# A change to a kernel

A Trainium2 kernel in raw Bass. Each change is traced through the code before it is run; then its result is given, and at the end why.

## The inputs

From the reference program:

~~~python
D_MODEL = 1024
BATCH = 1
SEQ = 256
DEPTH = 1
CHUNK = 64
Q_BLOCK = 128
TOKEN_BLOCK = 128
EPS = 1e-6
SB_HEADS = 8
SB_HEAD_DIM = 64
SB_WIDTH = SB_HEADS * SB_HEAD_DIM
MLA_HEADS = 8
MLA_NOPE_DIM = 64
MLA_ROPE_DIM = 32
MLA_QK_DIM = MLA_NOPE_DIM + MLA_ROPE_DIM
MLA_V_DIM = 64
MLA_Q_RANK = 384
MLA_KV_RANK = 256
MLA_WIDTH = MLA_HEADS * MLA_V_DIM
ROPE_THETA = 10000.0
MIX_WIDTH = SB_WIDTH + MLA_WIDTH
IN_SPLITS = (SB_WIDTH, 2 * SB_WIDTH, 3 * SB_WIDTH,
             3 * SB_WIDTH + MLA_Q_RANK,
             3 * SB_WIDTH + MLA_Q_RANK + MLA_KV_RANK)
IN_PROJ_WIDTH = 3 * SB_WIDTH + MLA_Q_RANK + MLA_KV_RANK + MLA_ROPE_DIM
PEER_HEADS = 8
PEER_N_KEYS = 128
PEER_N_EXPERTS = PEER_N_KEYS * PEER_N_KEYS
PEER_KEY_DIM = 256
PEER_HALF_DIM = PEER_KEY_DIM // 2
PEER_TOPK = 16
DEPTH_2 = 2
GRID_W = 64
CTX_LEN = 256
FOURIER_WIDTH = D_MODEL // 4
FOURIER_GROUPS = 4
FOURIER_GROUP_DIM = FOURIER_WIDTH // FOURIER_GROUPS
DIFF_WIDTH = D_MODEL - FOURIER_WIDTH
def setup_inputs(seed=0):
    out = dict(first_inputs(seed))
    for name, value in second_inputs(seed + 1).items():
        if name != "x":
            out[name + "_2"] = value
    return out
def setup_inputs(seed=0):
    import zlib
    import numpy as np
    out = dict(_drawn_inputs(seed))
    spreads = {}
    factors = {'cq_norm': 5.559,
     'ckv_norm': 3.715,
     'q_norm': 4.879,
     'k_norm': 4.94,
     'sb_out_norm': 4.996,
     'mla_out_norm': 5.003,
     'ffn_norm': 8.0,
     'peer_w_q': 4.932,
     'peer_sub_keys': 4.917,
     'peer_u': 5.431,
     'peer_v': 4.919,
     'mix_norm_g_2': 2.792,
     'ev_lambda_q2_2': 8.0,
     'ev_lambda_k2_2': 8.0,
     'ev_subln_g_2': 25.98,
     'od_pw1_b_2': 43.292,
     'od_dw_b_2': 34.499,
     'od_ln_g_2': 91.336,
     'od_ln_b_2': 200.0,
     'od_pw2_b_2': 156.907,
     'ada_b_2': 3.474,
     'ffn_norm_g_2': 8.0,
     'ev_lambda_q1_2': 6.025,
     'ev_lambda_k1_2': 3.77}
    for name, (base, spread) in spreads.items():
        noise = np.random.default_rng([zlib.crc32(name.encode()), seed]).standard_normal(out[name].shape)
        drawn = base * np.exp(spread * noise) if base else spread * noise
        out[name] = __import__('jax').numpy.asarray(drawn.astype(out[name].dtype))
    for name, factor in factors.items():
        out[name] = (out[name] * factor).astype(out[name].dtype)
    return out
~~~

## The kernel

This version passes the check below. Parts that the changes do not touch are left out, as marked.

~~~python
from contextlib import ExitStack
import numpy as np
import concourse.bass as bass
from concourse import mybir
ALU = mybir.AluOpType
ACT = mybir.ActivationFunctionType
F32 = mybir.dt.float32
F32R = mybir.dt.float32r
I32 = mybir.dt.int32
U32 = mybir.dt.uint32
AX = mybir.AxisListType
P = 128
T = 256
TB = T // P
D = 1024
KC = D // P
EPS = 1e-6
H1 = 8
SBD = 64
# ... lines 20 to 24 left out
H2, VD = 6, 128
S2 = 2 * T
# ... lines 27 to 30 left out
PE_CONV = (3, 4, 5, 6, 7)
# ... lines 32 to 37 left out
NB = 4
LAMBDA_INIT = 0.2
FF_PEEL, FF_UNROLL, FF_LOOPS = 3, 4, 4
GB = 4
ROUND = 12582912.0
SB_ADA = 32
def ada_after(i, part):
    n = 4 * i + 2 * part
    return [("ada", n), ("ada", n + 1)] if n < SB_ADA else []
IN_ORDER = (6, 7, 8, 0, 1, 2, 3, 4, 5)
def plan_tiles():
# ... lines 49 to 57 left out
    t += [("eo", c) for c in range(8)]
    for layer in range(2):
        if layer:
            t += [("pw1", c) for c in range(16)] + [("pw2", c) for c in range(8)]
        for f in range(NF):
            t += [("a", layer, f), ("b", layer, f)]
            if f:
                t.append(("d", layer, f - 1))
        t.append(("d", layer, NF - 1))
    return t
def attention_rounds():
    for i in range(H1 + 4):
# ... lines 70 to 82 stand in the diff
        order += [("rep", c)] + ([("pw1", c + 3)] if c + 3 < KC else [])
        if c > PE_CONV[0]:
            order.append(("conv", c - 1))
    return order + [("rep", PE_CONV[-1]), ("conv", PE_CONV[-2]), ("mean", 0), ("conv", PE_CONV[-1])]
def plan_groups():
    uq, ukv = ([(what, tb, hf) for hf in range(2) for tb in range(TB)] for what in ("uq", "ukv"))
    g = [("lam",), ("norm", 0), ("in", 6), ("in", 7), ("in", 8), ("norm", 1), ("in", 0), ("norm", 2)]
    g += uq + [("in", 1)] + ukv + [("in", 2), ("in", 3), ("in", 4), ("in", 5)]
    for i, new, one, two_, three, four in attention_rounds():
        if three is not None:
            g.append(("pT", three))
        if new is not None:
            g.append(("z", new))
        if one is not None:
            g.append(("t", one))
        if new is not None:
            g.append(("qkT", new))
        if one is not None:
            g.append(("s", one))
        if i == H1 + 3:
            g.append(("norm", 3))
    g += [("norm", 4)] + [("wo", c) for c in range(4)]
    g += [("norm", 5)] + [("pq", c) for c in range(8)]
    g += [("ss", tb, q) for tb in range(TB) for q in range(4)]
    g += [("u", c) for c in range(UT // 2)]
    g += [("rt", 0), ("rt", 1)]
    g += [("u", c) for c in range(UT // 2, UT)]
    g += [("g", c) for c in range(T // GB)]
    g += [("vt", q) for q in range(4)]
    g += [("norm", 6)] + [("q", c) for c in range(3)] + [("f", 0), ("norm", 7)]
    g += [("fy", 0), ("fy", 1), ("fz", 0), ("fw", 0)]
# ... lines 114 to 125 stand in the diff
    g += [(what, c) for what, c in conv_order() if what != "rep"]
    g += [("norm", 10)] + [("pw2", c) for c in range(4)]
    g.append(("norm", 11))
    g += [(x, 1, f) for f in range(NF) for x in ("fa", "fb")]
    g.append(("norm", 12))
    return g
TILES = plan_tiles()
GROUPS = plan_groups()
TILE_NO = {name: n for n, name in enumerate(TILES)}
GROUP_NO = {name: n for n, name in enumerate(GROUPS)}
# ... lines 136 to 163 left out
PARAMS = [("attn_norm", 8), ("cq_norm", 3), ("ckv_norm", 2), ("sb_out_norm", 4), ("mla_out_norm", 4),
          ("ffn_norm", 8), ("ada_b", 96), ("mix_norm_g", 16), ("ffn_norm_g", 16), ("subln", 1),
          ("pw1_b", 16), ("dw_w", PE_CONV[0] * CONV), ("dw_p", len(PE_CONV) * TAPG * 4), ("dw_b", 8), ("ln_g", 8), ("ln_b", 8), ("pw2_b", 8),
          ("final_g", 8), ("cc", 16), ("lambdas", 4), ("q_norm", 96), ("k_norm", 96), ("fw", 128)]
CONSTS = [("ident", 128), ("ones", 128), ("iota", 128), ("ntri", 128), ("nones", 128),
# ... lines 169 to 176 left out
def build(nc, d):
    with ExitStack() as ctx:
        def sb(name, shape, dt=F32):
            return ctx.enter_context(nc.sbuf_tensor(name, shape, dt))
        def sem(name):
            return ctx.enter_context(nc.semaphore(name))
# ... lines 183 to 205 left out
        small = sb("small", [P, 64])
# ... lines 207 to 210 left out
        acc = [ctx.enter_context(nc.psum_tensor(f"acc{i}", [P, 512], F32)) for i in range(4)]
# ... lines 212 to 215 left out
        ident, ones, iota = con("ident"), con("ones"), con("iota")
        ntri, nones, mask = con("ntri"), con("nones"), con("mask")
        def cut(spec, base=0):
# ... lines 219 to 234 left out
        kpe = a1["kpe"].rearrange("p (b n) -> p b n", b=TB)
# ... lines 236 to 241 left out
        qt = a1["qt"].rearrange("p (b h e) -> p b h e", b=TB, h=H1)
        kt = a1["kt"].rearrange("p (b h e) -> p b h e", b=TB, h=H1)
        vt = a1["vt"].rearrange("p (b h e) -> p b h e", b=TB, h=H1)
# ... lines 245 to 251 left out
        sc = a2["sc"].rearrange("p (b m n) -> p b m n", b=TB, n=NKEY)
        cand = a2["cand"].rearrange("p (h n) -> p h n", h=PH)
        oh = a2["oh"].rearrange("p (n a) -> p n a", a=TOPK)
        a2r = cut([("s", 256), ("iu", 256), ("i", 256), ("b", 128), ("bu", 128), ("ab", 256), ("au", 256),
                   ("out", TB * 384)], base=J * T // 2 + 12288)
# ... lines 257 to 261 left out
        r_out = a2r["out"].rearrange("p (b q n) -> p b q n", b=TB, q=3)
# ... lines 263 to 266 left out
        a3_spec = ([("cst2", c2n), ("ctx", 2048), ("hc", 2048), ("kall", H2 * S2), ("vall", 4 * H2 * VD),
                  ("qf", H2 * T), ("rot", H2 * T), ("fT", 2 * T), ("Y", TB * 512), ("ZT", 2 * T),
                  ("E0", 2 * S2), ("E1", 2 * S2), ("aT", 4 * T), ("oT", H2 * T), ("osq", H2 * T),
                  ("orn", H2 * T), ("mix2", 2048), ("fs", 2 * T), ("fg", 2 * T)])
        a3, a3_at = cut(a3_spec), offsets(a3_spec)[0]
        hch, hcl = (nc.alloc_sbuf_tensor_at(name, [P, KC, T], F32R, offset=arena_at + 4 * a3_at[place][0])
                    for name, place in (("hch", "ctx"), ("hcl", "osq")))
        c2 = {k: a3["cst2"][:, a:b] for k, (a, b) in c2o.items()}
        ctxT = a3["ctx"].rearrange("p (c t) -> p c t", t=T)
        hc = a3["hc"].rearrange("p (c t) -> p c t", t=T)
        kall = a3["kall"].rearrange("p (h s) -> p h s", h=H2)
        vall = a3["vall"].rearrange("p (s n) -> p s n", s=4)
        qf = a3["qf"].rearrange("p (h t) -> p h t", h=H2)
        rot = a3["rot"].rearrange("p (h t) -> p h t", h=H2)
# ... lines 281 to 288 stand in the diff
        fg = a3["fg"].rearrange("p (b t) -> p b t", b=2)
        a4 = cut([("up", KC * UPW), ("cv", 2048), ("cv2", 2048), ("xc", 2048), ("sig", 512),
                  ("diag", len(PE_CONV) * TAPG * P), ("rep", 2 * 4 * REPW)], base=c2n + 4096)
        upad = a4["up"].rearrange("p (c n) -> p c n", c=KC)
        cv = a4["cv"].rearrange("p (c t) -> p c t", t=T)
        cv2 = a4["cv2"].rearrange("p (c t) -> p c t", t=T)
        xc = a4["xc"].rearrange("p (c t) -> p c t", t=T)
# ... lines 296 to 337 left out
        ada_used = sem("ada_used")
        rows_copied = sem("rows_copied")
        columns_made = sem("columns_made")
        ada_ready = sem("ada_ready")
        x_added = sem("x_added")
        v_by_act, v_by_dve = sem("v_by_act"), sem("v_by_dve")
        rotated = sem("rotated")
# ... lines 345 to 352 stand in the diff
        silued = sem("silued")
        final = sem("final")
        o_done, o_moved = sem("o_done"), sem("o_moved")
        mo_done, mo_moved = sem("mo_done"), sem("mo_moved")
        latent_weights = sem("latent_weights")
        gates = sem("gates")
        padded = sem("padded")
        diagonals = sem("diagonals")
# ... lines 361 to 366 left out
        def split_high(n, it=None, per=0):
# ... lines 368 to 372 left out
            nc.scalar.activation(wh[:, q % 2, :], ring[:, s, :], ACT.Copy).then_inc(high_ready, 1)
# ... lines 374 to 388 left out
        def full(eng, name):
            b = GROUP_NO[name] % NB
            if name in LAST_TILE:
                used(eng, LAST_TILE[name])
            else:
                eng.wait_ge(bank_full[b], bank_fills(name))
            return psr[b]
        def drains(ins, name):
            return ins.then_inc(bank_drained[GROUP_NO[name] % NB], 1)
        def drained(eng, name):
            b, u = use(GROUP_NO[name], NB)
            eng.wait_ge(bank_drained[b], u + 1)
# ... lines 401 to 408 left out
            def do(self, ins):
                ins.then_inc(self.s, 1)
                self.n += 1
                self.eng.wait_ge(self.s, self.n)
# ... lines 413 to 479 left out
        def _(pe):
            mm = nc.tensor.matmul
            g_at = [0]
            def bank(name):
                assert GROUPS[g_at[0]] == name, (GROUPS[g_at[0]], name)
                b, u = use(g_at[0], NB)
                g_at[0] += 1
                if u:
                    pe.wait_ge(bank_drained[b], u)
                return psr[b]
            def fills(ins, name):
                ins.then_inc(bank_full[GROUP_NO[name] % NB], 1)
# ... lines 492 to 576 left out
            def columns(pair):
                pe.wait_ge(rows_copied, pair + 1)
                for m in range(2):
                    n = 4 * pair + 2 * m
                    last = mm(acc[0][:, n:n + 2], rows[:, pair % 2, m * P:(m + 1) * P], con("sel"), start=True, stop=True,
                              skip_group_check=True)
# ... lines 583 to 628 left out
            def log_sums(hd):
                ps = bank(("t", hd))
                pe.wait_ge(fails, hd + 1)
# ... lines 632 to 639 left out
            for i, new, one, two_, three, four in attention_rounds():
# ... lines 641 to 676 left out
                if four is not None:
# ... lines 678 to 680 left out
                    outputs(acc[3], lambda tb: vt[:, tb, four, :], two["PT"][:, four % 2, :], four).then_inc(mo_done, 1)
# ... lines 682 to 733 left out
            def expert_out(it=None, first=False):
                for j in range(KC):
# ... lines 736 to 739 left out
                    def products(act_part, weights, start=False, stop=False):
                        for tb in range(TB):
                            for half in range(2):
                                last = mm(acc[2 * tb + half][:, :], act_part[:, j, tb * P:(tb + 1) * P],
                                          weights[:, w, half * 512:(half + 1) * 512], start=start, stop=stop,
                                          skip_group_check=True)
# ... lines 746 to 770 left out
            for tb in range(TB):
                ps = bank(("fy", tb))
                for n, m in enumerate(("dc", "ds")):
                    for c in range(2):
                        last = mm(ps[:, (2 * n + c) * P:(2 * n + c + 1) * P], fT[:, c, tb * P:(tb + 1) * P], c2[m],
                                  start=True, stop=True)
                fills(last, ("fy", tb))
            ps = bank(("fz", 0))
            drained(pe, ("fy", 0))
            drained(pe, ("fy", 1))
            for c in range(2):
                for n, m in enumerate(("ct", "nst")):
                    for tb in range(TB):
                        last = mm(ps[:, c * T:(c + 1) * T], Y[:, tb, (2 * n + c) * P:(2 * n + c + 1) * P],
                                  c2[m][:, tb * T:(tb + 1) * T], start=(n + tb == 0), stop=(n + tb == 2))
            fills(last, ("fz", 0))
            ps = bank(("fw", 0))
            drained(pe, ("fz", 0))
            fw = par("fw").rearrange("p (c n) -> p c n", c=2)
            for g in range(4):
                r, c = 64 * (g % 2), g // 2
                last = mm(ps[r:r + 64, c * T:(c + 1) * T], fw[r:r + 64, c, :], ZT[r:r + 64, c, :],
                          start=True, stop=True)
            fills(last, ("fw", 0))
# ... lines 795 to 797 left out
            banks = [(what, parts, bank((what, "B"))) for what, parts in (("v2", h_parts), ("vc", hc_parts))]
            split_tokens([TILE_NO["ev", m] for m in range(2)], 256,
                         [(ps[:, tb * T:(tb + 1) * T], what, parts, tb) for what, parts, ps in banks for tb in range(TB)])
            split_tokens([TILE_NO["ev", 2 + m] for m in range(4)], 512,
                         [(acc[2 * s + tb][:, :], (s, tb), parts, tb) for s, parts in enumerate((hc_parts, h_parts))
                          for tb in range(TB)])
            pe.wait_ge(rotated, 2)
            for what, i in diff_order():
                hd, tb = i // 2, i % 2
                if what == "s2":
                    for c in range(2):
                        ps = bank(("s2", i, c))
# ... lines 810 to 835 stand in the diff
                ps = bank(("eo", c))
                fills(features(ps, "eo", c, mix2), ("eo", c))
            def ffn(layer):
                per = 3 * FF_UNROLL
                def up(what, f, it, turn=None):
                    n = TILE_NO[what, layer, f]
                    b, ub = use(GROUP_NO["f" + what, layer, f], NB)
                    pe.wait_ge(bank_drained[b], at(it, 2 * FF_UNROLL, lambda g: g // NB, GROUP_NO["f" + what, layer, f]))
                    split_product(n, [(psr[b][:, 0:T], chunk(k), *h_parts(k)) for k in range(KC)], (0,), it=it, per=per, turn=turn)
                def down(f, it):
                    q = NF * layer + f
                    pe.wait_ge(fg_low, q + 1 if it is None else it * FF_UNROLL + (q + 1))
                    split_product(TILE_NO["d", layer, f],
                                  [(acc[c // 2][:, (c % 2) * T:(c % 2 + 1) * T], chunk(c), fgh[:, f % 2, :], fgl[:, f % 2, :])
# ... lines 850 to 862 left out
            def replicas(c):
                n = PE_CONV.index(c)
                drained(pe, ("pw1", c))
                for b in range(4):
                    if n:
                        pe.wait_ge(rep_moved, 4 * (n - 1) + b + 1)
                    for r in range(4):
                        last = mm(acc[b][32 * r:32 * r + 32, 0:REPW], ident[:, 32 * b:32 * b + 32],
                                  upad[:, c, r:r + REPW], start=True, stop=True, skip_group_check=True)
                    last.then_inc(rep_made, 1)
            def packed_conv(c):
                n = PE_CONV.index(c)
                ps = bank(("conv", c))
                pe.wait_ge(rep_moved, 4 * (n + 1))
                for k in range(TAPG):
                    for b in range(4):
                        last = mm(ps[32 * b:32 * b + 32, 0:T], diag[:, n, k, 32 * b:32 * b + 32],
                                  rep[:, n % 2, b, 4 * k:4 * k + T], start=(k == 0), stop=(k == TAPG - 1),
                                  skip_group_check=True)
                fills(last, ("conv", c))
# ... lines 883 to 909 left out
        def _(act):
            st = Steps(act, act_step)
            A = nc.scalar.activation
            def norm(k, src, n, waits, prev=None, piece_ready=None):
# ... lines 914 to 920 left out
                for q in range((n + 1) // 2):
# ... lines 922 to 924 left out
                    A(sq[:, c0 * T:c1 * T], src[:, c0:c1, :], ACT.Square).then_inc(squares, 1)
            def added(n, step=1):
                return lambda q: act.wait_ge(x_added, n + step * (q + 1))
            def rootof(k):
                drained(act, ("norm", k))
                A(rms[:, :], ms[:, :], ACT.Sqrt).then_inc(root, 1)
# ... lines 931 to 939 left out
            drains(A(small[:, 2:4], ps[:, 0:2], ACT.Exp), ("lam",))
            def h_highs(k, turn):
                for q in range(4):
# ... lines 943 to 946 left out
                    A(hh[:, 2 * q:2 * q + 2, :], h[:, 2 * q:2 * q + 2, :], ACT.Copy).then_inc(h_high, 1)
# ... lines 948 to 955 left out
            def latent_ready(what):
                for hf in range(2):
                    for tb in range(TB):
# ... lines 959 to 961 left out
                        else:
                            kv = ps[:, :].rearrange("p (h e) -> p h e", h=4)
                            A(kt[:, tb, 4 * hf:4 * hf + 4, 0:NOPE], kv[:, :, 0:NOPE], ACT.Copy).then_inc(act_step, 1)
                            st.n += 1
                            ins = A(vt[:, tb, 4 * hf:4 * hf + 4, :], kv[:, :, NOPE:2 * NOPE], ACT.Copy)
                        drains(ins, (what, tb, hf))
            def head_roots(n):
                act.wait_ge(head_ms, n + 1)
                A(small[:, 24 + 16 * n:40 + 16 * n], small[:, 8:24], ACT.Sqrt).then_inc(head_root, 1)
            def copy_rows(tiles):
                if tiles:
# ... lines 973 to 977 left out
                    A(rows[:, pair % 2, :], a[:, 0:2 * P], ACT.Copy).then_inc(rows_copied, 1)
            h_highs(0, 0)
            for c in IN_ORDER:
# ... lines 981 to 992 left out
                elif c == 7:
                    A(cq[:, 2, :], ps[:, 0:T], ACT.Copy).then_inc(act_step, 1)
                    st.n += 1
                    ins = A(ckv[:, 0, :], ps[:, T:2 * T], ACT.Copy)
                else:
                    A(ckv[:, 1, :], ps[:, 0:T], ACT.Copy).then_inc(act_step, 1)
                    st.n += 1
                    ins = A(kpe[:, :, :], ps[:, T:T + 64].rearrange("p (b n) -> p b n", b=TB), ACT.Copy)
                drains(ins, ("in", c))
# ... lines 1002 to 1018 left out
            for i, new, one, two_, three, four in attention_rounds():
                if two_ is not None:
                    drained(act, ("t", two_))
                    A(two["dd"][:, two_ % 2, :], two["la"][:, two_ % 2, :], ACT.Exp).then_inc(weights_in, 1)
# ... lines 1023 to 1033 left out
                    drains(ins, ("s", two_))
                if three is not None:
# ... lines 1036 to 1038 left out
                    drains(A(two["PT"][:, three % 2, :], ps[:, 0:ATT], ACT.Copy), ("pT", three))
# ... lines 1040 to 1049 left out
                if new is not None:
                    ps = full(act, ("qkT", new))
                    drains(A(qkT[0:QKD, new, :], ps[0:QKD, :], ACT.Copy), ("qkT", new))
                if three is not None and three % 2:
                    act.wait_ge(o_done, three + 1)
                    A(sbT[:, three // 2, :], acc[1][:, 0:T], ACT.Copy).then_inc(o_moved, 1)
# ... lines 1056 to 1059 left out
                if four is not None and four % 2:
                    act.wait_ge(mo_done, four + 1)
                    A(mlaT[:, four // 2, :], acc[3][:, 0:T], ACT.Copy).then_inc(mo_moved, 1)
# ... lines 1063 to 1070 left out
            for c in range(8):
                highs_after(("pq", 2 * c), ("pq", 2 * c + 1))
                ps = full(act, ("pq", c))
                drains(A(qT[:, 2 * c:2 * c + 2, :], ps[:, :], ACT.Copy), ("pq", c))
            split_high(TILE_NO["u", 0])
            split_high(TILE_NO["u", 1])
            for tb in range(TB):
                for q in range(4):
                    ps = full(act, ("ss", tb, q))
                    drains(A(sc[:, tb, 4 * q:4 * q + 4, :], ps[:, :].rearrange("p (m n) -> p m n", n=NKEY), ACT.Copy),
                           ("ss", tb, q))
            g0, t0 = GROUP_NO["u", 0], TILE_NO["u", 0]
            def activate(it=None, last=0):
                for i in range(NB):
# ... lines 1085 to 1091 left out
                    part = arena[:, at_:at_ + 512] if it is None else arena[:, bass.ds(at_, 512)]
                    A(part, psr[b][:, :], ACT.Gelu).then_inc(bank_drained[b], 1)
            turns = UT // NB
            for tb, (lo, hi) in enumerate(((0, 3), (3, turns // 2))):
# ... lines 1096 to 1098 left out
                A(r_b[:, :, :], r_b[:, :, :], ACT.Exp).then_inc(router_exp, 1)
            for n in range(2):
                ps = full(act, ("rt", n))
                A(rT[:, 3, n * P:(n + 1) * P], ps[:, 2 * P:3 * P], ACT.Copy, scale=-1.0)
                drains(A(rT[:, 0:3, n * P:(n + 1) * P], ps[:, 0:3 * P].rearrange("p (q t) -> p q t", q=3), ACT.Copy),
# ... lines 1104 to 1107 left out
            def weigh(g_no):
# ... lines 1109 to 1112 left out
                A(row, iota, ACT.Abs, scale=-1.0, bias=rT[:, 0, t:t + 1]).then_inc(distances, 1)
                act.wait_ge(distances, g_no + 1)
                A(row, row, ACT.Relu, scale=rT[:, 3, t:t + 1], bias=rT[:, 2, t:t + 1]).then_inc(rows_by_act, 1)
# ... lines 1116 to 1124 left out
            def c_highs(j, it=None):
                a = j * T if it is None else it * (KC * T) + j * T
                part = arena[:, a:a + T] if it is None else arena[:, bass.ds(a, T)]
                A(hh[:, j % KC, :], part, ACT.Copy).then_inc(c_high, 1)
# ... lines 1129 to 1144 left out
            for half in range(2):
                A(vtok[:, half, :], acc[half][:, :], ACT.Copy).then_inc(v_by_act, 1)
# ... lines 1147 to 1150 left out
            for c in range(3):
                highs_after(("eq", 2 * c), ("eq", 2 * c + 1))
                ps = full(act, ("q", c))
                drains(A(qf[:, 2 * c:2 * c + 2, :], ps[:, :].rearrange("p (h t) -> p h t", h=2), ACT.Copy), ("q", c))
# ... lines 1155 to 1158 left out
            drains(A(fT[:, :, :], ps[:, :].rearrange("p (h t) -> p h t", h=2), ACT.Copy), ("f", 0))
            rootof(7)
            for tb in range(TB):
                ps = full(act, ("fy", tb))
                drains(A(Y[:, tb, :], ps[:, :], ACT.Copy), ("fy", tb))
            act.wait_ge(normed, 8)
            A(hch[:, :, :], hc, ACT.Copy).then_inc(hc_high, 1)
            ps = full(act, ("fz", 0))
            drains(A(ZT[:, :, :], ps[:, :].rearrange("p (h t) -> p h t", h=2), ACT.Copy), ("fz", 0))
            ps = full(act, ("fw", 0))
            drains(A(mix2[:, 6:8, :], ps[:, :].rearrange("p (h t) -> p h t", h=2), ACT.Copy), ("fw", 0))
            for c in range(3):
                highs_after(("ek", 2 * c), ("ek", 2 * c + 1))
                ps = full(act, ("k", c))
                drains(A(kall[:, 2 * c:2 * c + 2, T:S2], ps[:, :].rearrange("p (h t) -> p h t", h=2), ACT.Copy), ("k", c))
                ps = full(act, ("kc", c))
                drains(A(kall[:, 2 * c:2 * c + 2, 0:T], ps[:, :].rearrange("p (h t) -> p h t", h=2), ACT.Copy), ("kc", c))
            highs_after(("ev", 0), ("ev", 1))
            for what, s in (("v2", 2), ("vc", 0)):
                ps = full(act, (what, "B"))
                drains(A(vall[:, s:s + 2, 512:768], ps[:, :].rearrange("p (b n) -> p b n", b=2), ACT.Copy), (what, "B"))
            highs_after(("ev", 2), ("ev", 3))
# ... lines 1181 to 1216 stand in the diff
                    n = TILE_NO[name] + 2
                    if n <= TILE_NO["d", layer, NF - 1]:
                        split_high(n, it, per)
                def step(f, it=None):
                    b = GROUP_NO["fa", layer, f] % NB
                    ahead(("a", layer, f), it)
                    used(act, TILE_NO["a", layer, f], it, per)
                    A(fs[:, f % 2, :], psr[b][:, 0:T], ACT.Silu).then_inc(bank_drained[b], 1)
# ... lines 1225 to 1229 left out
                    A(fgh[:, f % 2, :], fg[:, f % 2, :], ACT.Copy).then_inc(fg_high, 1)
# ... lines 1231 to 1233 left out
            norm(8, x[:, :, :], KC, [], prev=("norm", 7), piece_ready=lambda q: drained(act, ("eo", q)))
# ... lines 1235 to 1249 left out
            def replicas(c):
# ... lines 1251 to 1253 left out
                for b in range(4):
                    act.wait_ge(rep_made, 4 * n + b + 1)
                    A(rep[:, n % 2, b, :], acc[b][:, 0:REPW], ACT.Copy).then_inc(rep_moved, 1)
            for what, c in conv_order():
                if what == "pw1":
                    gate_of(c)
                elif what == "rep":
                    replicas(c)
                elif what == "conv":
                    ps = full(act, ("conv", c))
                    drains(A(cv[:, c, :], ps[:, 0:T], ACT.Identity, bias=par("dw_b")[:, c:c + 1]), ("conv", c))
# ... lines 1265 to 1280 left out
        def _(dve):
            V = nc.vector
            st = Steps(dve, dve_step)
            TT, TS, STT = V.tensor_tensor, V.tensor_scalar, V.scalar_tensor_tensor
            def norm(k, n=D):
                ps = full(dve, ("norm", k))
                drains(TS(ms[:, :], ps[:, 0:T], 1.0 / n, EPS, ALU.mult, ALU.add), ("norm", k))
# ... lines 1288 to 1310 left out
            def h_lows(turn):
                for q in range(4):
                    dve.wait_ge(h_high, 4 * turn + q + 1)
                    part = slice(2 * q, 2 * q + 2)
                    TT(hl[:, part, :], h[:, part, :], hh[:, part, :], ALU.subtract).then_inc(h_low, 1)
# ... lines 1316 to 1320 left out
            TT(small[0:64, 0:2], lam[0:64, 0:4:2], lam[0:64, 1:4:2], ALU.mult).then_inc(lam_in, 1)
# ... lines 1322 to 1330 left out
            subln = small[:, 6:7]
# ... lines 1332 to 1354 left out
            for n, (src, gname) in enumerate(((qt, "q_norm"), (kt, "k_norm"))):
                what = ("uq", "ukv")[n]
                for tb in range(TB):
                    for hf in range(2):
                        drained(dve, (what, tb, hf))
# ... lines 1360 to 1367 left out
                TS(hm, hm, 1.0 / QKD, EPS, ALU.mult, ALU.add).then_inc(head_ms, 1)
# ... lines 1369 to 1373 left out
                sn, cs = (sc_[:, q, :, :].unsqueeze(2).broadcast_to([P, TB, H1, 16]) for q in range(2))
# ... lines 1375 to 1379 left out
                TT(x2, rm[:, 2, :, :, :], rm[:, 3, :, :, :], ALU.add).then_inc(qk_ready, 1)
            for i, new, one, two_, three, four in attention_rounds():
                if two_ is not None:
# ... lines 1383 to 1385 left out
                    TT(two["pa"][:, two_ % 2, :], two["dd"][:, two_ % 2, :], mask, ALU.mult).then_inc(sb_probs, 1)
# ... lines 1387 to 1391 left out
                    TS(e[:, P:ATT], e[:, P:ATT], sm(b, 7), None, ALU.mult).then_inc(probs, 1)
                if one is not None:
                    ps = full(dve, ("t", one))
                    drained(dve, ("z", one))
                    drains(TT(two["la"][:, one % 2, :], ps[:, 0:ATT], two["dd"][:, one % 2, :], ALU.add), ("t", one))
                if new is not None:
# ... lines 1398 to 1403 left out
                    TT(two["spm"][:, b, :], sp_, mask, ALU.mult).then_inc(fails, 1)
                    drains(TT(two["dd"][:, b, :], ps[:, 0:ATT], sp_, ALU.subtract), ("z", new))
                if one is not None:
# ... lines 1407 to 1411 left out
                    TS(stat[:, b, 2:4], stat[:, b, 0:2], -QKD ** -0.5, None, ALU.mult).then_inc(neg_max, 1)
# ... lines 1413 to 1416 left out
            for c in range(4):
                ps = full(dve, ("wo", c))
                xs = x[:, 2 * c:2 * c + 2, :]
                drains(TT(xs, ps[:, :].rearrange("p (c t) -> p c t", c=2), xs, ALU.add), ("wo", c))
# ... lines 1421 to 1440 left out
            for tb in range(TB):
# ... lines 1442 to 1465 left out
                TT(r_out[:, tb, 2, :].rearrange("p (h k) -> p h k", h=PH), r_b[:, :, :],
                   small[:, 48:56].unsqueeze(2).broadcast_to([P, PH, TOPK]), ALU.mult).then_inc(routed, 1)
            def modulations():
                dve.wait_ge(columns_made, NADA // 2)
                ada_b = par("ada_b")
                TT(ada[:, :, :], acc[0][:, 0:2 * NADA].rearrange("p (n c) -> p n c", c=2),
                   ada_b.unsqueeze(2).broadcast_to([P, NADA, 2]), ALU.add).then_inc(ada_ready, 1)
# ... lines 1473 to 1483 left out
            def rows_of(t, b):
                TS(oneA[:, b, 0, :], iota, rT[:, 0, bass.ds(t, 1)], rT[:, 2, bass.ds(t, 1)], ALU.is_equal, ALU.mult)
                TT(oneB[:, b, :, :], iota.unsqueeze(1).broadcast_to([P, GB, P]),
                   rT[:, 1, bass.ds(t, GB)].unsqueeze(2).broadcast_to([P, GB, P]), ALU.is_equal).then_inc(rows_by_dve, 1)
            def onto(it, i):
                b = (GROUP_NO["g", 0] + i) % NB
                dve.wait_ge(bank_full[b], it + bank_fills(("g", i)))
                part = act_out[:, :, bass.ds(it * (NB * GB) + i * GB, GB)]
# ... lines 1492 to 1507 left out
            def c_lows(j, it=None):
                a = j * T if it is None else it * (KC * T) + j * T
                part = arena[:, a:a + T] if it is None else arena[:, bass.ds(a, T)]
                dve.wait_ge(c_high, j + 1 if it is None else it * KC + (j + 1))
                TT(hl[:, j % KC, :], part, hh[:, j % KC, :], ALU.subtract).then_inc(c_low, 1)
# ... lines 1513 to 1527 left out
            for half in range(2):
                V.tensor_copy(vtok[:, 2 + half, :], acc[2 + half][:, :]).then_inc(v_by_dve, 1)
            for q in range(4):
                ps = full(dve, ("vt", q))
                xs = x[:, 2 * q:2 * q + 2, :]
                drains(TT(xs, ps[:, :].rearrange("p (c t) -> p c t", c=2), xs, ALU.add), ("vt", q))
# ... lines 1534 to 1540 left out
            for n in range(2):
                for c in range(3):
                    drained(dve, ("qk"[n], c))
                src = (qf, kall[:, :, T:S2])[n]
                for r in range(0, P, 64):
                    V.tensor_copy(rot[r:r + 32, :, :], src[r + 32:r + 64, :, :])
                    ins = V.tensor_copy(rot[r + 32:r + 64, :, :], src[r:r + 32, :, :])
                st.do(ins)
                TT(rot[:, :, :], rot[:, :, :], c2["sin"].unsqueeze(1).broadcast_to([P, H2, T]), ALU.mult)
                st.do(TT(src, src, c2["cos"].unsqueeze(1).broadcast_to([P, H2, T]), ALU.mult))
                ins = TT(src, src, rot[:, :, :], ALU.add)
                ins.then_inc(rotated, 1)
                dve.wait_ge(rotated, n + 1)
            for i in range(2 * H2 + 1):
                if i < 2 * H2:
                    b = i % 2
                    for c in range(2):
                        ps = full(dve, ("s2", i, c))
                        ins = V.reduce_max(sm(b, c), ps[:, :], AX.X)
                    st.do(ins)
                    TS(stat[:, b, 2:4], stat[:, b, 0:2], -SBD ** -0.5, None, ALU.mult).then_inc(neg_max2, 1)
                if i >= 1:
                    n = i - 1
                    b = n % 2
                    drained(dve, ("s2", n, 0))
# ... lines 1566 to 1584 stand in the diff
                for m in range(2):
                    f = 2 * c + m
                    ins = STT(out=x[:, f, :], in0=ps[:, m * T:(m + 1) * T], scalar=mod(0, 2)[:, f:f + 1],
                              in1=x[:, f, :], op0=ALU.mult, op1=ALU.add)
                drains(ins, ("eo", c))
            def ffn(layer):
                per = 3 * FF_UNROLL
                def step(f, it=None):
                    ga, gb = GROUP_NO["fa", layer, f], GROUP_NO["fb", layer, f]
# ... lines 1594 to 1598 left out
                    TT(fg[:, f % 2, :], psr[bb][:, 0:T], fs[:, f % 2, :], ALU.mult).then_inc(bank_drained[bb], 1)
# ... lines 1600 to 1603 left out
                    TT(fgl[:, f % 2, :], fg[:, f % 2, :], fgh[:, f % 2, :], ALU.subtract).then_inc(fg_low, 1)
# ... lines 1605 to 1607 left out
                for f in range(KC):
                    STT(out=x[:, f, :], in0=acc[f // 2][:, (f % 2) * T:(f % 2 + 1) * T],
                        scalar=mod(layer, 5)[:, f:f + 1], in1=x[:, f, :], op0=ALU.mult, op1=ALU.add)\
                        .then_inc(x_added, 1)
            norm(8)
            drained(dve, ("eo", 3))
# ... lines 1614 to 1622 left out
            def gate(c):
                ps = full(dve, ("pw1", c))
                dve.wait_ge(gates, c + 1)
                drains(STT(out=upad[:, c, PADL:PADL + T], in0=ps[:, 0:T], scalar=pb[:, 2 * c:2 * c + 1],
                           in1=csig[:, c % 2, :], op0=ALU.add, op1=ALU.mult), ("pw1", c))
            chunks = range(PE_CONV[0])
            def convolve(k0, k1):
                n = len(chunks)
                with dve.Fori(k0, k1) as k:
                    for i, c in enumerate(chunks):
                        dve.wait_ge(dve_step, k * n + (st.n + i - k0 * n - n + 1))
                        STT(out=cv[:, c, :], in0=upad[:, c, bass.ds(k, T)], scalar=dw[:, bass.ds(k + c * CONV, 1)],
                            in1=cv[:, c, :], op0=ALU.mult, op1=ALU.add).then_inc(dve_step, 1)
# ... lines 1636 to 1638 left out
            for c in chunks:
                drained(dve, ("pw1", c))
                TS(cv[:, c, :], upad[:, c, 0:T], dw[:, c * CONV:c * CONV + 1], par("dw_b")[:, c:c + 1],
                   ALU.mult, ALU.add).then_inc(dve_step, 1)
# ... lines 1643 to 1651 left out
            drains(TS(ms[:, :], ps[:, 0:T], 1.0 / D, None, ALU.mult), ("mean", 0))
# ... lines 1653 to 1671 left out
            for c in range(4):
# ... lines 1673 to 1677 left out
                drains(ins, ("pw2", c))
            for c in range(4):
                drained(dve, ("pw2", c))
                xs = x[:, 2 * c:2 * c + 2, :]
                TT(xs, xs, cv2[:, 2 * c:2 * c + 2, :], ALU.add).then_inc(x_added, 1)
# ... lines 1683 to 1691 left out
        def _(pool):
# ... lines 1693 to 1714 left out
            pool.dma_start(a3["cst2"], d["consts2"]).then_inc(late_loaded, 16)
            pool.dma_start(a3["ctx"], d["ctx"]).then_inc(late_loaded, 16)
# ... lines 1717 to 1720 left out
            drained(pool, ("eo", 3))
            dw = par("dw_p").rearrange("p (c n) -> p c n", c=len(PE_CONV))
            pieces = [(i, k) for i in range(len(PE_CONV)) for k in range(2)]
# ... lines 1724 to 1841 left out
~~~

## The check

Each version is built for the chip and then run in the instruction-level simulator with its race detector on. The run must end, and the outputs must be finite and agree with the reference within bounds. A version can fail by a data race, a semaphore race, a deadlock, NaN or inf, wrong values, a read of memory that it has not written, or a refusal by the build. The simulator fills memory that was never written with NaN and refuses most reads of bytes that still belong to an earlier tile.

## Change 1, to the kernel above

~~~diff
--- before.py
+++ after.py
@@ -70,13 +70,15 @@
         yield i, (i if i < H1 else None), (i - 1 if 1 <= i <= H1 else None), (i - 2 if 2 <= i < H1 + 2 else None),\
             (i - 3 if 3 <= i < H1 + 3 else None), (i - 4 if i >= 4 else None)
 def diff_order():
-    for i in range(2 * H2 + 3):
+    for i in range(2 * H2 + 5):
         if i < 2 * H2:
             yield "s2", i
         if 2 <= i < 2 * H2 + 2:
             yield "aT", i - 2
-        if i >= 3 and i % 2 == 0:
+        if i % 2 == 0 and 4 <= i < 2 * H2 + 3:
             yield "o2", (i - 4) // 2
+        if i % 2 == 0 and i >= 6:
+            yield "sums", (i - 6) // 2
 def conv_order():
     order = [("pw1", c) for c in range(PE_CONV[0] + 3)]
     for c in PE_CONV[:-1]:
@@ -114,12 +116,8 @@
     for c in range(3):
         g += [("k", c), ("kc", c)]
     g += [("v2", "B"), ("vc", "B")]
-    for what, i in diff_order():
-        if what == "s2":
-            g += [("s2", i, 0), ("s2", i, 1)]
-        else:
-            g.append((what, i))
-    g += [("sn", p) for p in range(3)] + [("eo", c) for c in range(4)]
+    g += [("s2", i, c) for i in range(2 * H2) for c in range(2)]
+    g += [("rt2", p) for p in range(3)] + [("eo", c) for c in range(4)]
     g.append(("norm", 8))
     g += [(x, 0, f) for f in range(NF) for x in ("fa", "fb")]
     g.append(("norm", 9))
@@ -281,8 +279,11 @@
         fT = a3["fT"].rearrange("p (c t) -> p c t", c=2)
         Y = a3["Y"].rearrange("p (b n) -> p b n", b=TB)
         ZT = a3["ZT"].rearrange("p (c t) -> p c t", c=2)
-        E01 = [a3[k].rearrange("p (b s) -> p b s", b=2) for k in ("E0", "E1")]
-        aT = a3["aT"].rearrange("p (s t) -> p s t", s=4)
+        E01 = [[a3[k][:, b * S2:(b + 1) * S2] for b in range(2)] + [a3[last]]
+               for k, last in (("E0", "fs"), ("E1", "fg"))]
+        aT = [a3["aT"].rearrange("p (s t) -> p s t", s=4), a3["rot"][:, 0:4 * T].rearrange("p (s t) -> p s t", s=4)]
+        osq = a3["osq"].rearrange("p (h t) -> p h t", h=H2)
+        roots = a3["orn"].rearrange("p (n t) -> p n t", t=P)
         oT = a3["oT"].rearrange("p (h t) -> p h t", h=H2)
         mix2 = a3["mix2"].rearrange("p (c t) -> p c t", t=T)
         fs = a3["fs"].rearrange("p (b t) -> p b t", b=2)
@@ -345,8 +346,9 @@
         values_in = sem("values_in")
         neg_max2 = sem("neg_max2")
         diff_probs = sem("diff_probs")
-        o_squares = sem("o_squares")
-        o_root = sem("o_root")
+        aT_made, aT_moved = sem("aT_made"), sem("aT_moved")
+        o2_made, o2_moved = sem("o2_made"), sem("o2_moved")
+        o_summed, o_means, o_root, o_spread = sem("o_summed"), sem("o_means"), sem("o_root"), sem("o_spread")
         mixed2 = sem("mixed2")
         conv_sum = sem("conv_sum")
         centred = sem("centred")
@@ -810,26 +812,33 @@
                         fills(mm(ps[:, :], qf[64 * c:64 * c + 64, hd, tb * P:(tb + 1) * P],
                                  kall[64 * c:64 * c + 64, hd, :], start=True, stop=True), ("s2", i, c))
                 elif what == "aT":
-                    ps = bank(("aT", i))
+                    if i == 0:
+                        pe.wait_ge(values_in, 4)
+                    if i >= 2:
+                        pe.wait_ge(aT_moved, i - 1)
                     pe.wait_ge(diff_probs, i + 1)
                     for s in range(4):
-                        last = nc.tensor.transpose(ps[:, s * P:(s + 1) * P], E01[0][:, i % 2, s * P:(s + 1) * P],
-                                                   ident)
-                    fills(last, ("aT", i))
+                        last = nc.tensor.transpose(acc[i % 2][:, s * P:(s + 1) * P], E01[0][i % 3][:, s * P:(s + 1) * P], ident)
+                    last.then_inc(aT_made, 1)
+                elif what == "o2":
+                    if i:
+                        pe.wait_ge(o2_moved, i)
+                    pe.wait_ge(aT_moved, 2 * i + 2)
+                    for s in range(4):
+                        last = mm(acc[2][:, 0:T], vall[:, s, i * VD:(i + 1) * VD], aT[i % 2][:, s, :],
+                                  start=(s == 0), stop=(s == 3), skip_group_check=True)
+                    last.then_inc(o2_made, 1)
                 else:
-                    ps = bank(("o2", i))
-                    drained(pe, ("aT", 2 * i))
-                    drained(pe, ("aT", 2 * i + 1))
-                    if i == 0:
-                        pe.wait_ge(values_in, 4)
-                    for s in range(4):
-                        last = mm(ps[:, 0:T], vall[:, s, i * VD:(i + 1) * VD], aT[:, s, :],
-                                  start=(s == 0), stop=(s == 3))
-                    fills(last, ("o2", i))
+                    pe.wait_ge(o2_moved, i + 1)
+                    for tb in range(TB):
+                        n = 2 * (2 * i + tb)
+                        last = mm(acc[3][:, n:n + 2], osq[:, i, tb * P:(tb + 1) * P], ones[:, 0:2], start=True, stop=True,
+                                  skip_group_check=True)
+                    last.then_inc(o_summed, 1)
             for p_ in range(3):
-                ps = bank(("sn", p_))
-                pe.wait_ge(o_squares, p_ + 1)
-                fills(mm(ps[:, :], ones, a3["osq"][:, p_ * 512:(p_ + 1) * 512], start=True, stop=True), ("sn", p_))
+                ps = bank(("rt2", p_))
+                pe.wait_ge(o_spread, p_ + 1)
+                fills(mm(ps[:, :], ones, a3["orn"][:, p_ * 512:(p_ + 1) * 512], start=True, stop=True), ("rt2", p_))
             pe.wait_ge(mixed2, 3)
             drained(pe, ("fw", 0))
             for c in range(4):
@@ -1181,36 +1190,31 @@
             used(act, TILE_NO["ev", 5])
             for s in range(4):
                 A(vall[:, s, 0:512], acc[s][:, :], ACT.Copy).then_inc(values_in, 1)
-            for i in range(2 * H2 + 3):
-                if i < 2 * H2:
+            for what, i in diff_order():
+                if what == "s2":
                     b = i % 2
                     act.wait_ge(neg_max2, i + 1)
                     for c in range(2):
                         ps = full(act, ("s2", i, c))
-                        if i >= 2 and c == 0:
-                            full(act, ("aT", i - 2))
-                            act.wait_ge(diff_probs, i - 1)
-                        drains(A(E01[c][:, b, :], ps[:, :], ACT.Exp, scale=SBD ** -0.5,
+                        if i >= 3 and c == 0:
+                            act.wait_ge(aT_made, i - 2)
+                            act.wait_ge(diff_probs, i - 2)
+                        drains(A(E01[c][i % 3], ps[:, :], ACT.Exp, scale=SBD ** -0.5,
                                  bias=sm(b, 2 + c), accum_out=sm(b, 4 + c)), ("s2", i, c))
-                if 2 <= i < 2 * H2 + 2:
-                    n = i - 2
-                    ps = full(act, ("aT", n))
-                    if n >= 2:
-                        full(act, ("o2", n // 2 - 1))
-                    drains(A(aT[:, :, (n % 2) * P:(n % 2 + 1) * P], ps[:, :].rearrange("p (s t) -> p s t", s=4),
-                             ACT.Copy), ("aT", n))
-                if i >= 3 and i % 2 == 0:
-                    hd = (i - 4) // 2
-                    ps = full(act, ("o2", hd))
-                    drains(A(oT[:, hd, :], ps[:, 0:T], ACT.Copy), ("o2", hd))
-            drained(act, ("o2", H2 - 1))
-            drained(act, ("o2", H2 - 2))
-            pieces = [slice(p_ * 512, (p_ + 1) * 512) for p_ in range(3)]
-            for piece in pieces:
-                A(a3["osq"][:, piece], a3["oT"][:, piece], ACT.Square).then_inc(o_squares, 1)
-            for p_, piece in enumerate(pieces):
-                drained(act, ("sn", p_))
-                A(a3["orn"][:, piece], a3["osq"][:, piece], ACT.Sqrt).then_inc(o_root, 1)
+                    if i == 2 * H2 - 1:
+                        nc.scalar.preload_act_table_set("sqrt_and_others")
+                elif what == "aT":
+                    act.wait_ge(aT_made, i + 1)
+                    if i >= 4:
+                        act.wait_ge(o2_made, i // 2 - 1)
+                    A(aT[i // 2 % 2][:, :, (i % 2) * P:(i % 2 + 1) * P],
+                      acc[i % 2][:, :].rearrange("p (s t) -> p s t", s=4), ACT.Copy).then_inc(aT_moved, 1)
+                elif what == "o2":
+                    act.wait_ge(o2_made, i + 1)
+                    A(osq[:, i, :], acc[2][:, 0:T], ACT.Square)
+                    A(oT[:, i, :], acc[2][:, 0:T], ACT.Copy).then_inc(o2_moved, 1)
+            act.wait_ge(o_means, 1)
+            A(small[:, 20:32], small[:, 8:20], ACT.Sqrt).then_inc(o_root, 1)
             def ffn(layer):
                 per = 3 * FF_UNROLL
                 def ahead(name, it):
@@ -1566,19 +1570,22 @@
                     drained(dve, ("s2", n, 1))
                     st.do(V.reciprocal(stat[:, b, 6:8], stat[:, b, 4:6]))
                     st.do(TT(sm(b, 7), sm(b, 7), lam_s, ALU.mult))
-                    e0, e1 = E01[0][:, b, :], E01[1][:, b, :]
+                    e0, e1 = E01[0][n % 3], E01[1][n % 3]
                     st.do(TS(e1, e1, sm(b, 7), None, ALU.mult))
                     STT(out=e0, in0=e0, scalar=sm(b, 6), in1=e1, op0=ALU.mult, op1=ALU.subtract)\
                         .then_inc(diff_probs, 1)
+            dve.wait_ge(o_summed, H2)
+            TS(small[:, 8:20], acc[3][:, 0:4 * H2:2], 1.0 / VD, EPS, ALU.mult, ALU.add).then_inc(o_means, 1)
+            dve.wait_ge(o_root, 1)
+            st.do(V.reciprocal(small[:, 20:32], small[:, 20:32]))
             for p_ in range(3):
-                ps = full(dve, ("sn", p_))
-                drains(TS(a3["osq"][:, p_ * 512:(p_ + 1) * 512], ps[:, :], 1.0 / VD, EPS, ALU.mult, ALU.add),
-                       ("sn", p_))
+                part = slice(4 * p_, 4 * p_ + 4)
+                TT(roots[:, part, :], ident.unsqueeze(1).broadcast_to([P, 4, P]),
+                   small[:, 20 + 4 * p_:24 + 4 * p_].unsqueeze(2).broadcast_to([P, 4, P]), ALU.mult).then_inc(o_spread, 1)
             for p_ in range(3):
                 piece = slice(p_ * 512, (p_ + 1) * 512)
-                dve.wait_ge(o_root, p_ + 1)
-                st.do(V.reciprocal(a3["orn"][:, piece], a3["orn"][:, piece]))
-                STT(out=a3["mix2"][:, piece], in0=a3["oT"][:, piece], scalar=subln, in1=a3["orn"][:, piece],
+                ps = full(dve, ("rt2", p_))
+                STT(out=a3["mix2"][:, piece], in0=a3["oT"][:, piece], scalar=subln, in1=ps[:, :],
                     op0=ALU.mult, op1=ALU.mult).then_inc(mixed2, 1)
             for c in range(4):
                 ps = full(dve, ("eo", c))
~~~

### Trace

1. The diff, hunk by hunk.
 - `diff_order` runs to 17 rounds, restricts `"o2"`, and adds `"sums"`.
 - `plan_groups` takes `aT` and `o2` out of the rotating banks and replaces `sn` with `rt2`.
 - Views: `E01` gets three slots (the third in `fs`/`fg`), `aT` gets two (the second in `rot`), and `osq` and `roots` (over `orn`) are added.
 - Semaphores: `o_squares` goes; `aT_made`, `aT_moved`, `o2_made`, `o2_moved`, `o_summed`, `o_means` and `o_spread` arrive.
 - PE: `aT` uses `acc[0]`/`acc[1]`, `o2` uses `acc[2]`, `sums` uses `acc[3]`, and `rt2` uses rotating banks.
 - ACT: follows `diff_order`, squares from PSUM, and takes one small Sqrt on `small[:, 20:32]`.
 - DVE: means into `small[:, 8:20]`, reciprocal, diagonal `roots`, and an STT that reads `rt2` from PSUM.

2. Order by hand. Round 2 gives s2 2 and aT 0; round 4 gives s2 4, aT 2, o2 0; round 6 gives s2 6, aT 4, o2 1, sums 0. Round 13 gives aT 11, round 14 o2 5 and sums 4, and round 16 sums 5. All 12 transposes and all 6 heads appear once. The plan lists the 24 s2 groups, then rt2 0-2, then eo 0-3, and PE calls `bank` in that order, so its assertion holds.

3. Do the acc banks collide with the V copies? ACT copies `acc[s]` with `values_in`, and PE does `pe.wait_ge(values_in, 4)` at aT 0, ahead of every new acc write. For aT 2, `aT_moved >= 1` means `acc[0]` was emptied; for aT 11, `aT_moved >= 10` covers aT 9 in `acc[1]`. For o2 i, `o2_moved >= i` frees `acc[2]`. These waits separate the engines by bank.

4. Are the E slots reused too early? ACT at s2 3 writes slot 0 after `aT_made >= 1` and `diff_probs >= 1`; at s2 11 it writes slot 2 after both reach 9, which covers n = 8. The third slot is 2*T = 512 columns against S2 = 512. `fs` and `fg` are next used in `ffn`, after this phase.

5. The statistics still alternate over two slots while the E wait became one round weaker. Can ACT's `accum_out=sm(b, 4 + c)` at round i overwrite values the reciprocal of n = i-2 still needs? `neg_max2 >= i+1` is raised in DVE round i, after round i-1, where `st.do(V.reciprocal(...))` for n = i-2 was waited for. The later STT reads columns 6 and an E slot, not 4:6. This is closed by `neg_max2`.

6. The aT slots: ACT at aT 4 rewrites slot 0 after `o2_made >= 1`; aT 10 rewrites slot 1 after `o2_made >= 4`, which is o2 3, its last reader. The 1024 columns fit in `rot`'s 1536. The rotation ended with `dve.wait_ge(rotated, n + 1)` before any `neg_max2`, so the `rot` bytes are free.

7. `hcl` covers `osq` and the first 512 columns of `orn`. Its V readers finish before ACT passes `used(act, TILE_NO["ev", 5])`, and `osq` is written later still. The Square carries no increment, but the Copy after it carries `o2_moved`. The Trainium skill's PSUM page states that the ScalarE queue is strict FIFO and that engine-attached updates fire on completion, so sums i after `o2_moved >= i+1` reads a finished square.

8. Values: sums writes column 2*(2i+tb), the last pair being 22:24, and each `start=True` clears bits, not the data in other columns. The strided read `0:24:2` gives 12 means. `small[:, 8:32]` lies in columns head statistics used earlier, leaving 6:7 for `subln` alone. `roots` holds ident times the 12 reciprocals, and `ones` sums over partitions, giving each token's root in all rows. Index 2i+tb times 128 matches `oT`'s head and token layout. The arithmetic is sound. `preload_act_table_set` is not described by the Trainium skill; it does not alter data.

9. Semaphore cycle inside the loop? ACT s2 i needs aT i-3, issued by PE in round i-1; PE aT i needs diff_probs i+1, from DVE round i+1, whose scores PE issued in the same or an earlier round. ACT aT 4 needs o2 0, whose own wait is for aT 0 and 1. No cycle appears.

10. Next, the rotating banks' drain accounting. `bank` takes u from the group number and does `pe.wait_ge(bank_drained[b], u)`, so each earlier use of bank b must contribute one drain. Each s2 group is drained by ACT through `drains(A(E01[c][i % 3], ...), ("s2", i, c))`. The old `sn` was drained by `drains(TS(...), ("sn", p_))`, a block that the diff removes.

11. Who drains `rt2`? PE takes `ps = bank(("rt2", p_))` and fills it. DVE does `ps = full(dve, ("rt2", p_))`, then the STT with `in1=ps[:, :]` ending in `.then_inc(mixed2, 1)`. That increment goes to `mixed2`, and `full` only waits. No `drains` names `rt2` and ACT never touches it.

12. Number the groups from G = rt2 0: rt2 1 is G+1, rt2 2 is G+2, eo 0 is G+3, eo 1 is G+4. With NB = 4, eo 0 uses the bank of G-1, s2 (11, 1), which is drained, so it proceeds. eo 1 uses the bank of rt2 0. If rt2 0 was use u-1 there, the bank's drain count is u-1: all uses before it, none for it. PE waits for u.

13. Can another increment supply the missing one? `pe.wait_ge(mixed2, 3)` shows that the data was consumed but raises nothing on `bank_drained`. The later drains in that bank start with eo 1's own, which needs PE to fill it first. DVE in turn needs eo 1 full for its `x` update, and ACT's `norm(8, ...)` waits for `drained(act, ("eo", q))`. PE, DVE and ACT therefore all stop. The left-out helpers are called with a group number alone, and the 18-group shift changes the banks, not this deficit.

14. Ranking: the slot reuse, statistics and acc accesses are ordered by printed waits, and no build refusal shows. The missing drain of `rt2` is certain on every schedule. The forecast is a run that reaches eo 1 and hangs, with PE on `bank_drained`.

Verdict before the run: it deadlocks (chance of passing: 4 in 100).

### Result

The version deadlocked.

~~~text
DeadlockException: Deadlock detected!
simulate(): machine quiescent with 21 timeline(s) still parked — deadlock:
  core 0 I-11624: parked on SemWait { wait: SyncWait { sync_type: semaphore, id: 118, ant_name: Some("bank_full0"), wait_mode: sem_ge_imm, wait_value: Some(43), wait_reg: None }, receive_overhead_ns: 7 }
  core 0 I-12864: parked on SemWait { wait: SyncWait { sync_type: semaphore, id: 124, ant_name: Some("bank_drained2"), wait_mode: sem_ge_imm, wait_value: Some(67), wait_reg: None }, receive_overhead_ns: 35 }
[cut]
~~~

## Trying a fix

Steps 11 to 13 found it: the `rt2` STT never drains. With `UT` likely 64, `bank_full0` 43 is DVE at `eo` 1, group 264, and `bank_drained2` 67 is Pool's `drained(pool, ("eo", 3))`. PE's line is cut. The STT must drain; PE can await those drains.

~~~diff
--- before.py
+++ after.py
@@ -840,5 +840,6 @@
                 pe.wait_ge(o_spread, p_ + 1)
                 fills(mm(ps[:, :], ones, a3["orn"][:, p_ * 512:(p_ + 1) * 512], start=True, stop=True), ("rt2", p_))
-            pe.wait_ge(mixed2, 3)
+            for p_ in range(3):
+                drained(pe, ("rt2", p_))
             drained(pe, ("fw", 0))
             for c in range(4):
@@ -1586,6 +1587,6 @@
                 piece = slice(p_ * 512, (p_ + 1) * 512)
                 ps = full(dve, ("rt2", p_))
-                STT(out=a3["mix2"][:, piece], in0=a3["oT"][:, piece], scalar=subln, in1=ps[:, :],
-                    op0=ALU.mult, op1=ALU.mult).then_inc(mixed2, 1)
+                drains(STT(out=a3["mix2"][:, piece], in0=a3["oT"][:, piece], scalar=subln, in1=ps[:, :],
+                           op0=ALU.mult, op1=ALU.mult), ("rt2", p_))
             for c in range(4):
                 ps = full(dve, ("eo", c))
~~~

Each `rt2` bank now gets its missing increment when its STT completes, and PE waits for all three before it reads `mix2`, so the bank is free and the data is written. Every later count in those banks balances too. `mixed2` is no longer raised; a left-out wait on it would hang, though none is printed. Faults in the norm's values or in later phases, hidden until now, are the other risk. A pass is likely. Chance of passing: 84 in 100.

The patched version passed the check.

The pass confirms that the missing `rt2` drains caused the hang; the patched version was not run on a chip. It does not test the value of `UT`, a guess at left-out lines on which reading the message's waits as `eo` 1 and `eo` 3 rests. The count 43 comes from `bank_fills`, whose body is left out, so it cannot be recomputed here. The patch cures the fault and gives up no part of the change. The declaration `mixed2 = sem("mixed2")` has no printed use left and could go.

## Why change 1 failed

The rule is in the code: `bank` does `pe.wait_ge(bank_drained[b], u)`, with u counting every earlier use of that bank, so each group must be drained once. In the first kernel the TS with `drains(..., ("sn", p_))` protected the banks.

A chip would hang too (not run): the count is never reached, and the Trainium skill's hang page names unsatisfiable semaphore waits as a cause.

The trace in hindsight. The forecast before the run was right, and steps 10 to 13 decided it. One side remark in step 13 is false: it says the left-out helpers are called with a group number alone, but the printed calls are `use(GROUP_NO[name], NB)` and `bank_fills(name)`, the latter with a group's name. The verdict does not rest on it.

The result agrees with step 12's bank arithmetic if `UT` is a multiple of four. The printed lines show waits on `bank_full0` and `bank_drained2`; PE's wait at eo 1, named in step 14, is not among them. Step 8 took the effect of `preload_act_table_set` on trust.

The slot reuse, statistics and acc waits of steps 3 to 9 stand unchanged in the patched version, whose clean run with the race detector settles those doubts for the simulator only. No second fault showed.

To carry over. When a change replaces a group in a rotating bank plan, check that the new group's reader increments that bank's drain semaphore. A private semaphore such as `mixed2` shows the data was consumed but does not release the bank to a later user that counts drains.
